# A change to a kernel

A Trainium2 kernel in Tile. Each change is traced through the code before it is run; then its result is given, and at the end why.

## The inputs

From the reference program:

~~~python
D_MODEL = 1024
BATCH = 1
SEQ = 1024
DEPTH = 1
GDN_HEAD_K = 128
GDN_HEAD_V = 128
GDN_HEADS = D_MODEL // GDN_HEAD_V
GDN_CONV = 4
GDN_CHUNK = 64
GDN_QK_DIM = GDN_HEADS * GDN_HEAD_K
GDN_V_DIM = GDN_HEADS * GDN_HEAD_V
GDN_CONV_DIM = 2 * GDN_QK_DIM + GDN_V_DIM
ATT_HEAD_DIM = 128
ATT_HEADS = D_MODEL // ATT_HEAD_DIM
ATT_KV_HEADS = 2
ATT_Q_DIM = ATT_HEADS * ATT_HEAD_DIM
ATT_KV_DIM = ATT_KV_HEADS * ATT_HEAD_DIM
IDX_HEADS = 8
IDX_DIM = 64
TOPK_MAX = 256
Q_BLOCK = 128
ROPE_THETA = 500000.0
ROPE_FRACTION = 4
D_FF = 4 * D_MODEL
EPS = 1e-6
IN_SPLITS = (GDN_CONV_DIM, GDN_V_DIM, GDN_HEADS, GDN_HEADS,
             ATT_Q_DIM, ATT_KV_DIM, ATT_KV_DIM,
             IDX_HEADS * IDX_DIM, IDX_DIM, IDX_HEADS,
             D_MODEL, D_MODEL)
IN_PROJ_DIM = (GDN_CONV_DIM + GDN_V_DIM + 2 * GDN_HEADS + ATT_Q_DIM + 2 * ATT_KV_DIM
               + IDX_HEADS * IDX_DIM + IDX_DIM + IDX_HEADS + 2 * D_MODEL)
kernel_name = "hybrid_gdn_dsa_gated_merge"
def setup_inputs(seed: int = 0) -> dict:
    key = jax.random.key(seed)
    ks = jax.random.split(key, 14)
    f32 = jnp.float32
    def gain(k, n):
        return 1.0 + 0.02 * jax.random.normal(k, (DEPTH, n), f32)
    x = jax.random.normal(ks[0], (BATCH, SEQ, D_MODEL), f32)
    norm_mix_g = gain(ks[1], D_MODEL)
    w_in = jax.random.normal(ks[2], (DEPTH, D_MODEL, IN_PROJ_DIM), f32) * D_MODEL ** -0.5
    conv_w = jax.random.normal(ks[3], (DEPTH, GDN_CONV, GDN_CONV_DIM), f32) * GDN_CONV ** -0.5
    a_log = jnp.log(jax.random.uniform(ks[4], (DEPTH, GDN_HEADS), f32, 1.0, 16.0))
    dt = jnp.exp(jax.random.uniform(ks[5], (DEPTH, GDN_HEADS), f32, math.log(1e-3), math.log(1e-1)))
    dt_bias = dt + jnp.log(-jnp.expm1(-dt))
    gdn_norm_g = gain(ks[6], GDN_HEAD_V)
    q_norm_g = gain(ks[7], ATT_HEAD_DIM)
    k_norm_g = gain(ks[8], ATT_HEAD_DIM)
    w_out = jax.random.normal(ks[9], (DEPTH, D_MODEL, D_MODEL), f32) * D_MODEL ** -0.5
    norm_mlp_g = gain(ks[10], D_MODEL)
    w_mlp_up = jax.random.normal(ks[11], (DEPTH, D_MODEL, D_FF), f32) * D_MODEL ** -0.5
    w_mlp_down = jax.random.normal(ks[12], (DEPTH, D_FF, D_MODEL), f32) * D_FF ** -0.5
    return {"x": x, "norm_mix_g": norm_mix_g, "w_in": w_in, "conv_w": conv_w,
            "a_log": a_log, "dt_bias": dt_bias, "gdn_norm_g": gdn_norm_g,
            "q_norm_g": q_norm_g, "k_norm_g": k_norm_g, "w_out": w_out,
            "norm_mlp_g": norm_mlp_g, "w_mlp_up": w_mlp_up, "w_mlp_down": w_mlp_down}
def setup_inputs(seed=0):
    import zlib
    import numpy as np
    out = dict(_drawn_inputs(seed))
    spreads = {}
    factors = {'norm_mix_g': 3.883,
     'gdn_norm_g': 8.0,
     'q_norm_g': 8.0,
     'k_norm_g': 8.0,
     'norm_mlp_g': 11.997}
    for name, (base, spread) in spreads.items():
        noise = np.random.default_rng([zlib.crc32(name.encode()), seed]).standard_normal(out[name].shape)
        drawn = base * np.exp(spread * noise) if base else spread * noise
        out[name] = __import__('jax').numpy.asarray(drawn.astype(out[name].dtype))
    for name, factor in factors.items():
        out[name] = (out[name] * factor).astype(out[name].dtype)
    return out
~~~

## The kernel

This version passes the check below. Parts that the changes do not touch are left out, as marked.

~~~python
import math
from contextlib import ExitStack
import numpy as np
import concourse.bass as bass
import concourse.tile as tile
from concourse import mybir
F32 = mybir.dt.float32
F32R = mybir.dt.float32r
BF16 = mybir.dt.bfloat16
F16 = mybir.dt.float16
I32 = mybir.dt.int32
AF = mybir.ActivationFunctionType
OP = mybir.AluOpType
AX = mybir.AxisListType
PSUM = bass.MemoryType.PSUM
DRAM = bass.MemoryType.DRAM
P = 128
S = 1024
D = 1024
NB = S // P
KT = D // P
HALF = 512
H = 8
FF = 4096
EPS = 1e-6
TOPK = 256
NEG = -1.0e30
LOW = -3.0e38
C_GK = 1024
C_GV = 2048
C_GZ = 3072
C_GA = 4096
C_GB = 4104
C_AQ = 4112
C_AK = 5136
C_AV = 5392
C_IQ = 5648
C_IK = 6160
C_IW = 6224
C_GATEA = 6232
C_GATEB = 7256
def body(tc, a, out, dbg=None):
    nc = tc.nc
    ctx = ExitStack()
    V, A, G, PE, SY = nc.vector, nc.scalar, nc.gpsimd, nc.tensor, nc.sync
    def pool(name, bufs=1, side=None, space=None):
        kw = {}
        if space is not None:
            kw["space"] = space
        elif side is not None:
            kw["side"] = side
        if space is not DRAM:
            kw["reuse_waits"] = "tile"
        es = ExitStack()
        p = es.enter_context(tc.tile_pool(name=name, bufs=bufs, **kw))
        return p, es
    def dump(name, ap):
        if dbg and name in dbg:
            SY.dma_start(dbg[name], ap)
# ... lines 60 to 66 left out
    dr, dr_es = pool("dr", space=DRAM)
    htp, ht_es = pool("htp", side="left")
    mkp, mk_es = pool("mkp", side="left")
    scp, sc_es = pool("scp", side="left")
    ident = cst.tile([P, P], F32, name="ident")
    SY.dma_start(ident, a["c_ident"])
    triu = cst.tile([P, P], F32, name="triu")
    SY.dma_start(triu, a["c_triu"])
    cmask = cst.tile([P, P], F32, name="cmask")
    SY.dma_start(cmask, a["c_mask"])
    ropeA = cst.tile([P, 2, NB, 32], F32, name="ropeA")
    SY.dma_start(ropeA, a["c_ropea"])
    ropeI = cst.tile([P, 2, NB, 16], F32, name="ropeI")
    SY.dma_start(ropeI, a["c_ropei"])
    xinit = cst.tile([P, 8, 32], F32, name="xinit")
    SY.dma_start(xinit, a["c_xinit"])
    ones = cst.tile([P, P], F32, name="ones")
    G.memset(ones, 1.0)
    NV = 96 + 8 + 8 + 1
    vecs = cst.tile([P, NV], F32, name="vecs")
    qng = cst.tile([P, P], F32, name="qng")
    kng = cst.tile([P, P], F32, name="kng")
    SY.dma_start(qng, a["q_norm_g"].to_broadcast([P, P]))
    SY.dma_start(kng, a["k_norm_g"].to_broadcast([P, P]))
    dtb = cst.tile([P, H], F32, name="dtb")
    alg = cst.tile([P, H], F32, name="alg")
    SY.dma_start(dtb, a["dt_bias"].to_broadcast([P, H]))
    SY.dma_start(alg, a["a_log"].to_broadcast([P, H]))
    ht_hi = [[htp.tile([P, HALF], F32R, name=f"hh{k}_{h}") for h in range(2)] for k in range(KT)]
    ht_lo = [[htp.tile([P, HALF], F32R, name=f"hl{k}_{h}") for h in range(2)] for k in range(KT)]
    def rsq(pl, dst, src, n, tag):
        t = pl.tile([P, n], F32, name=tag + "t")
        V.tensor_scalar(dst.bitcast(I32), src.bitcast(I32), -0.5, float(0x5F3759DF), op0=OP.mult, op1=OP.add)
        for _ in range(3):
            V.scalar_tensor_tensor(t, dst, -0.5, src, op0=OP.mult, op1=OP.mult)
            V.tensor_tensor(t, t, dst, op=OP.mult)
            V.scalar_tensor_tensor(dst, t, 1.5, dst, op0=OP.add, op1=OP.mult)
    def split(hi, lo, src, eng=None):
        A.activation(hi, src, AF.Copy)
        V.tensor_tensor(lo, src, hi.bitcast(F32), op=OP.subtract)
    def wunit(wp, pieces, width, zero=False):
        raw = wp.tile([P, KT, width], F32, name="wraw")
        if zero:
            G.memset(raw, 0.0)
        for dst, src, n in pieces:
            SY.dma_start(raw[:, :, dst:dst + n], w_in[:, src:src + n].rearrange("(k p) c -> p k c", p=P))
        hi = wp.tile([P, KT, width], F32R, name="whi")
        lo = wp.tile([P, KT, width], F32R, name="wlo")
        split(hi, lo, raw)
        return hi, lo
    def mm_c(ps, wh, wl, c0, half):
        n = 0
        for k in range(KT):
            h_, l_ = wh[:, k, c0:c0 + P], wl[:, k, c0:c0 + P]
            for l, r in ((h_, ht_hi[k][half]), (h_, ht_lo[k][half]), (l_, ht_hi[k][half])):
                PE.matmul(ps, l, r, start=n == 0, stop=n == 3 * KT - 1)
                n += 1
    def mm_t(ps, wh, wl, tb):
        half, o = tb // 4, (tb % 4) * P
        n = 0
        for k in range(KT):
            h_, l_ = ht_hi[k][half][:, o:o + P], ht_lo[k][half][:, o:o + P]
            for l, r in ((h_, wh[:, k, :]), (h_, wl[:, k, :]), (l_, wh[:, k, :])):
                PE.matmul(ps, l, r, start=n == 0, stop=n == 3 * KT - 1)
                n += 1
    def norm_stats(pl, xs, n):
        ss = pl.tile([P, n], F32, name="nss")
        for i, xt in enumerate(xs):
            junk = pl.tile([P, D], F32, name="njunk")
            A.activation(junk, xt, AF.Square, accum_out=ss[:, i:i + 1])
        ms = pl.tile([P, n], F32, name="nms")
        V.tensor_scalar(ms, ss, 1.0 / D, EPS, op0=OP.mult, op1=OP.add)
        r = pl.tile([P, n], F32, name="nr")
        rsq(pl, r, ms, n, "n")
        return r
    def norm_transpose(pl, pp, xs, r, gcol, hi, lo, tag):
        ys = []
        for i, xt in enumerate(xs):
            y = pl.tile([P, D], F32, name="nys", bufs=5)
            V.tensor_scalar(y, xt, r[:, i:i + 1], None, op0=OP.mult)
            ys.append(y)
        for k in range(KT):
            ps = pp.tile([P, 4, P], F32, name=tag)
            for i in range(4):
                PE.transpose(ps[:, i, :], ys[i][:, k * P:(k + 1) * P], ident)
            pf = ps.rearrange("p a b -> p (a b)")
            A.activation(hi[k], pf, AF.Copy, scale=vecs[:, gcol + k:gcol + k + 1])
            V.scalar_tensor_tensor(lo[k], pf, vecs[:, gcol + k:gcol + k + 1], hi[k].bitcast(F32),
                                   op0=OP.mult, op1=OP.subtract)
    wp, wp_es = pool("wp1", side="right")
    n1, n1_es = pool("n1", side="right")
    pd, pd_es = pool("pd", bufs=3, space=PSUM)
    p1, p1_es = pool("p1", bufs=2, space=PSUM)
    vrow = n1.tile([P, P], F32, name="vrow")
# ... lines 161 to 164 left out
    pv = p1.tile([P, 4, P], F32, name="tp")
    PE.transpose(pv[:, 0, :NV], vrow[:NV, :], ident[:NV, :NV])
    V.tensor_copy(vecs, pv[:, 0, :NV])
    g025 = cst.tile([P, 1], F32, name="g025")
    V.tensor_scalar(g025, vecs[:, 112:113], 0.25, None, op0=OP.mult)
    for half in range(2):
        xs = []
        for i in range(4):
            tb = half * 4 + i
            xt = n1.tile([P, D], F32, name="nx", bufs=5)
# ... lines 175 to 177 left out
        norm_transpose(n1, p1, xs, r, 96, [ht_hi[k][half] for k in range(KT)],
                       [ht_lo[k][half] for k in range(KT)], "tp")
    n1_es.close()
    ix, ix_es = pool("ix", side="right")
    ps_, ps_es = pool("ps_", bufs=1, space=PSUM)
    wh, wl = wunit(wp, [(0, C_GA, 8), (8, C_GB, 8), (16, C_IW, 8), (64, C_IK, 64)], P, zero=True)
    misc = ix.tile([P, S], F32, name="misc")
    for half in range(2):
        ps = pd.tile([P, HALF], F32, name="dd")
        mm_c(ps, wh, wl, 0, half)
        A.activation(misc[:, half * HALF:(half + 1) * HALF], ps, AF.Copy)
    mt = ix.tile([P, NB, P], F32, name="mt")
    for half in range(2):
        ps = p1.tile([P, 4, P], F32, name="tp")
# ... lines 192 to 194 left out
    def rope(pl, v, tab, nb, b0, heads, hd, tag):
        w = 2 * hd
        sw = pl.tile([P, nb, heads, w], F32, name=tag + "s")
        c_ = tab[:, 0, b0:b0 + nb, :]
        s_ = tab[:, 1, b0:b0 + nb, :]
        for hh in range(heads):
            V.tensor_tensor(sw[:, :, hh, 0:hd], v[:, :, hh, hd:w], s_[:, :, 0:hd], op=OP.mult)
            V.tensor_tensor(sw[:, :, hh, hd:w], v[:, :, hh, 0:hd], s_[:, :, hd:w], op=OP.mult)
            V.tensor_tensor(v[:, :, hh, 0:w], v[:, :, hh, 0:w], c_, op=OP.mult)
            V.tensor_tensor(v[:, :, hh, 0:w], v[:, :, hh, 0:w], sw[:, :, hh, :], op=OP.add)
    ikv = mt[:, :, 64:128].rearrange("p b (o d) -> p b o d", o=1)
    rope(ix, ikv, ropeI, NB, 0, 1, 8, "ri")
    khh = ix.tile([P, NB, P], F32R, name="khh")
    kll = ix.tile([P, NB, P], F32R, name="kll")
# ... lines 209 to 212 left out
    for nm, src in (("ikh", khh), ("ikl", kll)):
        t = ix.tile([P, S], F32R, name=nm)
        for half in range(2):
            ps = p1.tile([P, 4, P], F32, name="tp")
# ... lines 217 to 220 left out
    iw = cst.tile([P, NB, H], F32, name="iw")
    V.tensor_scalar(iw, mt[:, :, 16:24], float(8 ** -0.5 * 64 ** -0.5), None, op0=OP.mult)
    def col(name):
        return cst.tile([P, NB, H], F32, name=name)
    c64 = lambda t: t.rearrange("p b h -> p (b h)")
    gx, gt, gu, gl_, gd = (col(n) for n in ("gx", "gt", "gu", "gl_", "gd"))
    aexp = cst.tile([P, H], F32, name="aexp")
# ... lines 228 to 230 left out
    A.activation(gt, gt, AF.Exp, scale=-1.0)
    V.tensor_scalar(gu, gt, 1.0, None, op0=OP.add)
    A.activation(gl_, gu, AF.Ln)
    V.tensor_scalar(gd, gu, -1.0, None, op0=OP.add)
    V.tensor_tensor(gt, gt, gd, op=OP.subtract)
    V.reciprocal(gu, gu)
    V.tensor_tensor(gt, gt, gu, op=OP.mult)
    V.tensor_tensor(gl_, gl_, gt, op=OP.add)
    V.scalar_tensor_tensor(gl_, gx, 0.0, gl_, op0=OP.max, op1=OP.add)
# ... lines 240 to 242 left out
    V.tensor_scalar(beta, beta, 1.0, None, op0=OP.add)
    V.reciprocal(beta, beta)
    pg = p1.tile([P, 4, P], F32, name="tp")
# ... lines 246 to 256 left out
    scores = {qb: scp.tile([P, (qb + 1) * P], F32, name=f"sc{qb}") for qb in range(2, NB)}
    for u in range(2):
        wh, wl = wunit(wp, [(0, C_IQ + u * 256, 256)], 256)
        q = ix.tile([P, 6, 4, 64], F32, name="iq")
        for t2 in range(3):
            ps = pd.tile([P, 2, 256], F32, name="dd")
# ... lines 263 to 266 left out
        qs = ix.tile([P, 6, 4, P], F32R, name="iqs")
        for t2 in range(3):
            s_ = slice(2 * t2, 2 * t2 + 2)
            A.activation(qs[:, s_, :, 0:64], q[:, s_], AF.Copy)
            V.tensor_tensor(qs[:, s_, :, 64:128], q[:, s_], qs[:, s_, :, 0:64].bitcast(F32), op=OP.subtract)
        for qb in range(2, NB):
            n = (qb + 1) * P
            ps = p1.tile([P, 4, P], F32, name="tp")
            for i in range(4):
                PE.transpose(ps[:, i, :], qs[:, qb - 2, i, :].bitcast(F32), ident)
            qt = ix.tile([P, 4, P], F32R, name="iqt", bufs=2)
            A.activation(qt, ps, AF.Copy)
            for i in range(4):
                hd = 4 * u + i
                pq = ps_.tile([P, S], F32, name="sq")
# ... lines 282 to 285 left out
                rl = ix.tile([P, S], F32, name="irl", bufs=2)
# ... lines 287 to 296 left out
    ps_es.close()
    ix_es.close()
    wp_es.close()
    masks = {qb: mkp.tile([P, (qb + 1) * P], BF16, name=f"mk{qb}") for qb in range(NB)}
    def topk():
        thr = scp.tile([P, 6], F32, name="thr")
        cand = scp.tile([P, 6], F32, name="cand")
        cnt = scp.tile([P, 6], F32, name="cnt")
        tmp = scp.tile([P, 6], I32, name="tki")
        junk = scp.tile([P, S], F16, name="tkeq")
        V.memset(cand, 0.0)
        for bit in range(31, -1, -1):
            if bit < 31:
                V.tensor_scalar(cand.bitcast(I32), thr.bitcast(I32), 1 << bit, None, op0=OP.bitwise_xor)
            for qb in range(2, NB):
                V.tensor_scalar(junk[:, :(qb + 1) * P], scores[qb], cand[:, qb - 2:qb - 1], None,
                                op0=OP.is_ge, op1=OP.add, accum_out=cnt[:, qb - 2:qb - 1])
            if bit == 31:
                V.tensor_scalar(thr.bitcast(I32), cnt, float(TOPK), -1.0, op0=OP.is_ge, op1=OP.add)
            else:
                V.tensor_scalar(tmp, cnt, float(TOPK), float(1 << bit), op0=OP.is_ge, op1=OP.mult)
                V.tensor_tensor(thr.bitcast(I32), thr.bitcast(I32), tmp, op=OP.bitwise_xor)
            yield
        need = scp.tile([P, 6], F32, name="need")
        for qb in range(2, NB):
# ... lines 322 to 324 left out
        for qb in range(2, NB):
            n = (qb + 1) * P
            th = thr[:, qb - 2:qb - 1]
            eq = scp.tile([P, S], F16, name="tkeq")
            cum = scp.tile([P, S], F16, name="tkcm")
# ... lines 330 to 337 left out
    for qb in range(2):
# ... lines 339 to 341 left out
    tk = topk()
    def tk_step(n):
        for _ in range(n):
            next(tk, None)
    p1_es.close()
    pd_es.close()
    OG = dr.tile([H, P, S], F32, name="OG")
    ZA = [dr.tile([NB, 4, 32, 32], F32, name=f"ZA{h}") for h in range(H)]
    ZU = [dr.tile([NB * 4, 8, 4, 32], F32, name=f"ZU{h}") for h in range(H)]
    wp, wp_es = pool("wp2", bufs=2, side="right")
    gp, gp_es = pool("gp", side="right")
    pd, pd_es = pool("pd2", bufs=3, space=PSUM)
    pt, pt_es = pool("pt2", bufs=2, space=PSUM)
    pc, pc_es = pool("pc2", bufs=2, space=PSUM)
    po, po_es = pool("po2", bufs=1, space=PSUM)
    blk = lambda t, b: t[:, b * P:(b + 1) * P]
    def conv_silu2(ct, name, bufs):
        wh, wl = wunit(wp, [(0, ct * P, P)], P)
        u = gp.tile([P, 3 + S], F32, name="cu", bufs=2)
        G.memset(u[:, 0:3], 0.0)
        for half in range(2):
            ps = pd.tile([P, HALF], F32, name="dd")
            mm_c(ps, wh, wl, 0, half)
            A.activation(u[:, 3 + half * HALF:3 + (half + 1) * HALF], ps, AF.Copy)
        cw = [vecs[:, j * 24 + ct:j * 24 + ct + 1] for j in range(4)]
        o = gp.tile([P, S], F32, name=name, bufs=bufs)
        A.activation(o, u[:, 0:S], AF.Copy, scale=cw[0])
        for j in range(1, 4):
            V.scalar_tensor_tensor(o, u[:, j:j + S], cw[j], o, op0=OP.mult, op1=OP.add)
        A.activation(u[:, 0:S], o, AF.Tanh, scale=0.5)
        V.scalar_tensor_tensor(o, u[:, 0:S], 1.0, o, op0=OP.add, op1=OP.mult)
        return o
    def head(h):
        kt = conv_silu2(8 + h, "kt", 2)
        kd = gp.tile([P, NB, P], F32, name="kd", bufs=2)
        es = gp.tile([P, NB, P], F32, name="es", bufs=2)
        er = gp.tile([P, S], F32, name="er", bufs=1)
        am = gp.tile([P, NB, P], F32, name="am", bufs=1)
        kss = gp.tile([P, NB], F32, name="kss", bufs=2)
        grams = []
        for half in range(2):
            ps = pt.tile([P, 4, P], F32, name="tt")
            for i in range(4):
                PE.transpose(ps[:, i, :], blk(kt, half * 4 + i), ident)
            for i in range(4):
                b = half * 4 + i
                junk = gp.tile([P, P], BF16, name="gj")
                A.activation(junk, ps[:, i, :], AF.Square, accum_out=kss[:, b:b + 1])
                A.activation(kd[:, b, :], ps[:, i, :], AF.Copy, scale=egd[:, b, h:h + 1])
            ps = pt.tile([P, 4, P], F32, name="tt")
# ... lines 392 to 400 left out
        rk = gp.tile([P, NB], F32, name="rk", bufs=2)
        ke = gp.tile([P, NB], F32, name="ke", bufs=2)
        V.tensor_scalar(ke, kss, 4 * EPS, None, op0=OP.add)
        rsq(gp, rk, ke, NB, "rk")
        ck = gp.tile([P, NB], F32, name="ck", bufs=2)
        av = gp.tile([P, NB], F32, name="av", bufs=2)
        nb_ = gp.tile([P, NB], F32, name="nb", bufs=2)
        V.tensor_tensor(av, rk, beta[:, :, h], op=OP.mult)
        V.tensor_tensor(ck, rk, av, op=OP.mult)
        V.tensor_scalar(av, av, 0.5, None, op0=OP.mult)
        V.scalar_tensor_tensor(nb_, ck, -1.0, eg[:, :, h], op0=OP.mult, op1=OP.mult)
        for half in range(2):
            ps = pt.tile([P, 4, P], F32, name="tt")
# ... lines 414 to 423 left out
        sa = gp.tile([P, 32, 32], F32, name="t4", bufs=1)
        for r in range(4):
            SY.dma_start(sa[32 * r:32 * r + 32], ZA[h].rearrange("n q r c -> (n q) r c"))
        sx = gp.tile([P, 8, 32], F32, name="sx", bufs=1)
        stmp = gp.tile([P, 8, 32], F32, name="stmp", bufs=1)
        V.tensor_copy(sx, xinit)
        for j in range(31):
            w, m = j // 4 + 1, 31 - j
            V.tensor_tensor(stmp[:, :w, :m], sx[:, :w, j:j + 1].to_broadcast([P, w, m]),
                            sa[:, j + 1:, j][:, None, :].to_broadcast([P, w, m]), op=OP.mult)
            V.tensor_tensor(sx[:, :w, j + 1:], sx[:, :w, j + 1:], stmp[:, :w, :m], op=OP.subtract)
        for r in range(4):
            SY.dma_start(ZU[h][:, :, r, :], sx[32 * r:32 * r + 32])
        um = gp.tile([P, NB, P], F32, name="um", bufs=2)
        G.memset(um, 0.0)
        ud = gp.tile([P, NB, 32], F32, name="stmp", bufs=1)
        td = gp.tile([P, NB, 32], F32, name="td", bufs=1)
# ... lines 441 to 445 left out
        t64 = gp.tile([64, NB, 64], F32, name="t64", bufs=1)
# ... lines 447 to 449 left out
        ys = gp.tile([P, NB, 32], F32, name="sx", bufs=1)
        yp = pt.tile([P, NB, 32], F32, name="tt")
        for p_ in range(2):
# ... lines 453 to 456 left out
        for p_ in range(2):
            lo_ = slice(64 * p_, 64 * p_ + 32)
            A.activation(ys[lo_], yp[lo_], AF.Copy)
        xp = pt.tile([P, NB, 32], F32, name="tt")
        for p_ in range(2):
# ... lines 462 to 468 left out
        for p_ in range(2):
# ... lines 470 to 472 left out
        y6 = gp.tile([64, NB, 64], F32, name="y6", bufs=1)
        yp = pt.tile([P, NB, 64], F32, name="tt")
# ... lines 475 to 478 left out
        xp = pt.tile([P, NB, 64], F32, name="tt")
# ... lines 480 to 482 left out
        qt = conv_silu2(h, "qt", 2)
        qss = gp.tile([P, NB], F32, name="qss", bufs=2)
        aq = es
        for half in range(2):
            hs = slice(half * 4, half * 4 + 4)
            ps = pt.tile([P, 4, P], F32, name="tt")
            for i in range(4):
                PE.transpose(ps[:, i, :], blk(qt, half * 4 + i), ident)
            for i in range(4):
                b = half * 4 + i
                junk = gp.tile([P, P], BF16, name="gj")
                A.activation(junk, ps[:, i, :], AF.Square, accum_out=qss[:, b:b + 1])
            ps = pt.tile([P, 4, P], F32, name="tt")
# ... lines 496 to 501 left out
        V.tensor_tensor(qt, qt, er, op=OP.mult)
        vt = conv_silu2(16 + h, "t4", 1)
        vv = gp.tile([P, NB, P], F32, name="vv", bufs=2)
        for half in range(2):
            ps = pt.tile([P, 4, P], F32, name="tt")
# ... lines 507 to 512 left out
        oss = gp.tile([P, NB], F32, name="oss", bufs=2)
        st = None
        for b in range(NB):
            if b:
                p_ks = pc.tile([P, P], F32, name="cc")
                PE.matmul(p_ks, blk(kt, b), st, start=True, stop=True)
                p_o = po.tile([P, P], F32, name="oo")
                PE.matmul(p_o, blk(qt, b), st, start=True, stop=False)
                r = gp.tile([P, P], F32, name="sr", bufs=2)
                V.scalar_tensor_tensor(r, p_ks, nb_[:, b:b + 1], vv[:, b, :], op0=OP.mult, op1=OP.add)
            else:
                p_o = po.tile([P, P], F32, name="oo")
                r = vv[:, b, :]
            p_v = pc.tile([P, P], F32, name="cc")
            PE.matmul(p_v, um[:, b, :], r, start=True, stop=True)
            vn = gp.tile([P, P], F32, name="svn", bufs=2)
            A.activation(vn, p_v, AF.Copy)
            if b < NB - 1:
                p_s = pc.tile([P, P], F32, name="cc")
                PE.matmul(p_s, kd[:, b, :], vn, start=True, stop=True)
                sn = gp.tile([P, P], F32, name="sst", bufs=3)
# ... lines 534 to 540 left out
            junk = gp.tile([P, P], BF16, name="gj")
            A.activation(junk, p_o, AF.Square, accum_out=oss[:, b:b + 1])
        fo = gp.tile([P, NB], F32, name="fo", bufs=2)
        fe = gp.tile([P, NB], F32, name="fe", bufs=2)
# ... lines 545 to 549 left out
        og = gp.tile([P, S], F32, name="t4", bufs=1)
        for half in range(2):
            ps = pt.tile([P, 4, P], F32, name="tt")
# ... lines 553 to 561 left out
    for es in (po_es, pc_es, pt_es, pd_es, gp_es, wp_es):
        es.close()
    QD = dr.tile([S, H * P], F32, name="QD")
    OA = dr.tile([H, P, S], F32, name="OA")
    M1 = dr.tile([H, P, S], F32, name="M1")
    SG = dr.tile([H, P, S], F32, name="SG")
    ka, ka_es = pool("ka", side="right")
    wp, wp_es = pool("wp3", bufs=2, side="right")
    ap, ap_es = pool("ap", side="right")
    pd, pd_es = pool("pd3", bufs=4, space=PSUM)
    p1, p1_es = pool("p13", bufs=2, space=PSUM)
    kTh = [ka.tile([P, S], F32R, name=f"kTh{g}") for g in range(2)]
    kTl = [ka.tile([P, S], F32R, name=f"kTl{g}") for g in range(2)]
    vh = ka.tile([P, NB, 256], F32R, name="vh")
    vl = ka.tile([P, NB, 256], F32R, name="vl")
    def proj_t(c0):
        wh, wl = wunit(wp, [(0, c0, 256)], 256)
        t = ap.tile([P, NB, 256], F32, name="pj", bufs=2)
        for t2 in range(4):
            ps = pd.tile([P, 2, 256], F32, name="dd")
            for j in range(2):
                mm_t(ps[:, j, :], wh, wl, 2 * t2 + j)
            A.activation(t[:, 2 * t2:2 * t2 + 2, :], ps, AF.Copy)
        return t
    def norm_rope(t, gain):
        v = t.rearrange("p b (h d) -> p b h d", h=2)
        ss = ap.tile([P, NB, 2], F32, name="hss", bufs=2)
        for b in range(NB):
            for hh in range(2):
                junk = ap.tile([P, P], BF16, name="hj")
                A.activation(junk, v[:, b, hh, :], AF.Square, accum_out=ss[:, b, hh:hh + 1])
        sf = ss.rearrange("p b h -> p (b h)")
        V.tensor_scalar(sf, sf, 1.0 / P, EPS, op0=OP.mult, op1=OP.add)
        r = ap.tile([P, NB, 2], F32, name="hr", bufs=2)
        rsq(ap, r.rearrange("p b h -> p (b h)"), sf, 16, "hr")
        for b in range(NB):
            for hh in range(2):
                V.scalar_tensor_tensor(v[:, b, hh, :], v[:, b, hh, :], r[:, b, hh:hh + 1], gain,
                                       op0=OP.mult, op1=OP.mult)
        rope(ap, v, ropeA, NB, 0, 2, 16, "ra")
    t = proj_t(C_AK)
    norm_rope(t, kng)
    for g in range(2):
        for half in range(2):
            ps = p1.tile([P, 4, P], F32, name="tp")
            for i in range(4):
                PE.transpose(ps[:, i, :], t[:, half * 4 + i, g * P:(g + 1) * P], ident)
            hs = slice(half * HALF, (half + 1) * HALF)
            split(kTh[g][:, hs], kTl[g][:, hs], ps.rearrange("p a b -> p (a b)"))
    t = proj_t(C_AV)
    for b in range(0, NB, 4):
        split(vh[:, b:b + 4, :], vl[:, b:b + 4, :], t[:, b:b + 4, :])
    for u in range(4):
        t = proj_t(C_AQ + u * 256)
        norm_rope(t, qng)
        SY.dma_start(QD.rearrange("(b p) c -> p b c", p=P)[:, :, u * 256:(u + 1) * 256], t)
    for es in (p1_es, pd_es, ap_es, wp_es):
        es.close()
    wp, wp_es = pool("wp4", bufs=2, side="right")
    ap, ap_es = pool("ap4", side="right")
    pd, pd_es = pool("pd4", bufs=3, space=PSUM)
    pS, pS_es = pool("pS4", bufs=2, space=PSUM)
    pT, pT_es = pool("pT4", bufs=2, space=PSUM)
    pO, pO_es = pool("pO4", bufs=1, space=PSUM)
    def attend(qb, g):
        n = (qb + 1) * P
        ql = ap.tile([P, 4, P], F32, name="ql", bufs=2)
        SY.dma_start(ql, QD[qb * P:(qb + 1) * P, g * HALF:(g + 1) * HALF].rearrange("p (h d) -> p h d", h=4))
        ps = pT.tile([P, 4, P], F32, name="pt")
        for i in range(4):
            PE.transpose(ps[:, i, :], ql[:, i, :], ident)
        qh = ap.tile([P, 4, P], F32R, name="qh", bufs=2)
        qlo = ap.tile([P, 4, P], F32R, name="qlo", bufs=2)
        split(qh, qlo, ps)
        pr = []
        for i in range(4):
            pi = ap.tile([P, S], F32, name="pr", bufs=6)
            mx = ap.tile([P, 2], F32, name="mx", bufs=4)
            for c, c0 in enumerate(range(0, n, HALF)):
                c1 = min(n, c0 + HALF)
                s_ = pS.tile([P, HALF], F32, name="s")[:, :c1 - c0]
                PE.matmul(s_, qh[:, i, :], kTh[g][:, c0:c1], start=True, stop=False)
                PE.matmul(s_, qh[:, i, :], kTl[g][:, c0:c1], start=False, stop=False)
                PE.matmul(s_, qlo[:, i, :], kTh[g][:, c0:c1], start=False, stop=True)
                V.tensor_tensor_reduce(out=pi[:, c0:c1], in0=s_, in1=masks[qb][:, c0:c1], op0=OP.add, op1=OP.max,
                                       scale=P ** -0.5, scalar=LOW, accum_out=mx[:, c:c + 1])
            nm = ap.tile([P, 2], F32, name="nm", bufs=4)
            V.tensor_scalar(nm[:, 0:1], mx[:, 0:1], mx[:, 1:2] if n > HALF else mx[:, 0:1], -1.0,
                            op0=OP.max, op1=OP.mult)
            A.activation(pi[:, :n], pi[:, :n], AF.Exp, bias=nm[:, 0:1], accum_out=nm[:, 1:2])
            V.reciprocal(mx[:, 0:1], nm[:, 1:2])
            V.tensor_scalar(pi[:, :n], pi[:, :n], mx[:, 0:1], None, op0=OP.mult)
            pr.append(pi)
        o_ = pO.tile([P, 4, P], F32, name="o")
        of = o_.rearrange("p a b -> p (a b)")
        for kb in range(qb + 1):
            ps = pT.tile([P, 4, P], F32, name="pt")
            for i in range(4):
                PE.transpose(ps[:, i, :], pr[i][:, kb * P:(kb + 1) * P], ident)
            ph = ap.tile([P, HALF], F32R, name="ph", bufs=2)
            pl = ap.tile([P, HALF], F32R, name="pl", bufs=2)
            split(ph, pl, ps.rearrange("p a b -> p (a b)"))
            gs = slice(g * P, (g + 1) * P)
            PE.matmul(of, vh[:, kb, gs], ph, start=kb == 0, stop=False)
            PE.matmul(of, vh[:, kb, gs], pl, start=False, stop=False)
            PE.matmul(of, vl[:, kb, gs], ph, start=False, stop=kb == qb)
        oa = ap.tile([P, 4, P], F32, name="oa", bufs=2)
        A.activation(oa, o_, AF.Copy)
        SY.dma_start(OA[4 * g:4 * g + 4, :, qb * P:(qb + 1) * P].rearrange("h p c -> p h c"), oa)
    def gates(h):
        def tiles(c0):
            wh, wl = wunit(wp, [(0, c0 + h * P, P)], P)
            for half in range(2):
                ps = pd.tile([P, HALF], F32, name="dd")
                mm_c(ps, wh, wl, 0, half)
                th = ap.tile([P, HALF], F32, name="gth", bufs=2)
                A.activation(th, ps, AF.Tanh, scale=0.5)
                yield half, slice(half * HALF, (half + 1) * HALF), ps, th
        zz = ap.tile([P, S], F32, name="gz", bufs=1)
        og = ap.tile([P, S], F32, name="gog", bufs=1)
        SY.dma_start(og, OG[h])
        for half, hs, ps, th in tiles(C_GZ):
            V.scalar_tensor_tensor(zz[:, hs], th, 1.0, ps, op0=OP.add, op1=OP.mult)
            V.tensor_tensor(zz[:, hs], zz[:, hs], og[:, hs], op=OP.mult)
        for half, hs, ps, th in tiles(C_GATEA):
            V.scalar_tensor_tensor(zz[:, hs], th, 1.0, zz[:, hs], op0=OP.add, op1=OP.mult)
        SY.dma_start(M1[h], zz)
        for half, hs, ps, th in tiles(C_GATEB):
            V.tensor_scalar(th, th, 1.0, 0.5, op0=OP.add, op1=OP.mult)
            SY.dma_start(SG[h][:, hs], th)
    for qb in range(NB):
# ... lines 693 to 695 left out
    if dbg and "OA" in dbg:
        for h in range(H):
            t = ap.tile([P, S], F32, name="gz")
            SY.dma_start(t, OA[h])
            SY.dma_start(dbg["OA"][h], t)
    for es in (pO_es, pT_es, pS_es, pd_es, ap_es, wp_es, ka_es, mk_es, ht_es):
# ... lines 702 to 706 left out
    p1, p1_es = pool("p15", bufs=2, space=PSUM)
    pd, pd_es = pool("pd5", bufs=4, space=PSUM)
    woh, wol = [], []
    for k in range(KT):
        raw = wo.tile([P, D], F32, name="wor", bufs=2)
        SY.dma_start(raw, w_out[k * P:(k + 1) * P, :])
        woh.append(wo.tile([P, D], F32R, name=f"woh{k}"))
        wol.append(wo.tile([P, D], F32R, name=f"wol{k}"))
        split(woh[k], wol[k], raw)
    x1 = [xp.tile([P, D], F32, name=f"x1_{b}") for b in range(NB)]
    h2h, h2l = {}, {}
    def merge_out(tb):
        ts = slice(tb * P, (tb + 1) * P)
        SY.dma_start(x1[tb], x[ts, :])
        tiles = []
        for nm, src in (("mo", OA), ("ms", SG), ("mm", M1)):
            t = wo.tile([P, H, P], F32, name=nm, bufs=1)
            SY.dma_start(t, src[:, :, ts].rearrange("h p c -> p h c"))
            tiles.append(t)
        o_, s_, m_ = tiles
        V.tensor_tensor(o_, o_, s_, op=OP.mult)
        V.tensor_tensor(o_, o_, m_, op=OP.add)
        mh = wo.tile([P, H, P], F32R, name="mh", bufs=2)
        ml = wo.tile([P, H, P], F32R, name="ml", bufs=2)
        split(mh, ml, o_)
        for c in range(2):
            cs = slice(c * HALF, (c + 1) * HALF)
            ps = pd.tile([P, HALF], F32, name="dd")
# ... lines 735 to 740 left out
    def norm2(half, tmp, pp):
        for k in range(KT):
            h2h[k, half] = h2p[half].tile([P, HALF], F32R, name=f"h2h{k}_{half}")
            h2l[k, half] = h2p[half].tile([P, HALF], F32R, name=f"h2l{k}_{half}")
        xs = x1[half * 4:half * 4 + 4]
        r = norm_stats(tmp, xs, 4)
        norm_transpose(tmp, pp, xs, r, 104, [h2h[k, half] for k in range(KT)],
                       [h2l[k, half] for k in range(KT)], "tp")
# ... lines 749 to 765 left out
    FC = 4
    for fc in range(FF // (FC * P)):
        hid = {}
        for f in range(FC):
            f0 = (fc * FC + f) * P
            raw = mp.tile([P, KT, P], F32, name="ur", bufs=2)
            SY.dma_start(raw, w_up[:, f0:f0 + P].rearrange("(k p) c -> p k c", p=P))
            uh = mp.tile([P, KT, P], F32R, name="uh", bufs=2)
            ul = mp.tile([P, KT, P], F32R, name="ul", bufs=2)
            split(uh, ul, raw)
            for half in range(2):
                ps = pu.tile([P, HALF], F32, name="up")
# ... lines 778 to 782 left out
                rl = mp.tile([P, HALF], F32, name="rl", bufs=2)
                A.activation(rl, ps, AF.Relu)
                A.activation(rl, rl, AF.Square)
                hh_ = mp.tile([P, HALF], F32R, name="hidh", bufs=10)
                hl_ = mp.tile([P, HALF], F32R, name="hidl", bufs=10)
                split(hh_, hl_, rl)
                hid[f, half] = (hh_, hl_)
        for c in range(2):
            cs = slice(c * HALF, (c + 1) * HALF)
            dw = []
            for f in range(FC):
                f0 = (fc * FC + f) * P
                raw = mp.tile([P, HALF], F32, name="dr", bufs=3)
                SY.dma_start(raw, w_down[f0:f0 + P, cs])
                dh = mp.tile([P, HALF], F32R, name="dh", bufs=6)
                dl = mp.tile([P, HALF], F32R, name="dl", bufs=6)
                split(dh, dl, raw)
                dw.append((dh, dl))
            for tb in range(NB):
                half, o0 = tb // 4, (tb % 4) * P
                ps = pw.tile([P, HALF], F32, name="dn")
# ... lines 804 to 813 left out
    for es in (pw_es, pu_es, mp_es, h2b_es, h2a_es, xp_es, dr_es, cst_es):
        es.close()
def constants():
    c = {}
    c["c_ident"] = np.eye(P, dtype=np.float32)
# ... lines 819 to 821 left out
    fa = [float.fromhex(s) for s in (
        "0x1.0p+0", "0x1.c2ef76p-2", "0x1.8d275ep-3", "0x1.5dc95ap-4", "0x1.341190p-5", "0x1.0f5386p-6",
        "0x1.ddee9cp-8", "0x1.a4ee40p-9", "0x1.72ba44p-10", "0x1.46831ap-11", "0x1.1f91f0p-12",
        "0x1.fa8b84p-14", "0x1.be2188p-15", "0x1.88ec22p-16", "0x1.5a0f4ep-17", "0x1.30c94ep-18")]
    def table(f):
        ang = np.arange(S, dtype=np.float32)[:, None] * np.array(f, np.float32)[None, :]
        cs, sn = np.cos(ang), np.sin(ang)
        t = np.stack([np.concatenate([cs, cs], 1), np.concatenate([-sn, sn], 1)]).astype(np.float32)
        return np.ascontiguousarray(t.reshape(2, NB, P, -1).transpose(2, 0, 1, 3))
# ... lines 831 to 838 left out
_INS = ["x", "norm_mix_g", "w_in", "conv_w", "a_log", "dt_bias", "gdn_norm_g", "q_norm_g", "k_norm_g",
        "w_out", "norm_mlp_g", "w_mlp_up", "w_mlp_down"]
def kernel(**inputs):
# ... lines 842 to 847 left out
    for n, v in host.items():
        v = np.ascontiguousarray(v)
        arrays[f"in_{n}_dram"] = v
        aps[n] = nc.dram_tensor(f"in_{n}_dram", v.shape, mybir.dt.from_np(v.dtype), kind="ExternalInput").ap()
    o = nc.dram_tensor("out_0_dram", (1, S, D), F32, kind="ExternalOutput").ap()
# ... lines 853 to 857 left out
~~~

## The check

Each version is built for the chip and then run in the instruction-level simulator with its race detector on. The run must end, and the outputs must be finite and agree with the reference within bounds. A version can fail by a data race, a semaphore race, a deadlock, NaN or inf, wrong values, a read of memory that it has not written, or a refusal by the build. The simulator fills memory that was never written with NaN and refuses most reads of bytes that still belong to an earlier tile. Tile gives a tile its slot at its first write; tiles of one tag take their slots in the order in which the code first writes them, while other ready work may be reordered; a deadlock over slots is found when the kernel is built.

## Change 1, to the kernel above

~~~diff
--- before.py
+++ after.py
@@ -25,7 +25,8 @@
 EPS = 1e-6
 TOPK = 256
 NEG = -1.0e30
-LOW = -3.0e38
+LOW = -1.0e38
+BIG = 3.0e38
 C_GK = 1024
 C_GV = 2048
 C_GZ = 3072
@@ -104,8 +105,8 @@
     def split(hi, lo, src, eng=None):
         A.activation(hi, src, AF.Copy)
         V.tensor_tensor(lo, src, hi.bitcast(F32), op=OP.subtract)
-    def wunit(wp, pieces, width, zero=False):
-        raw = wp.tile([P, KT, width], F32, name="wraw")
+    def wunit(wp, pieces, width, zero=False, rb=2):
+        raw = wp.tile([P, KT, width], F32, name="wraw", bufs=rb)
         if zero:
             G.memset(raw, 0.0)
         for dst, src, n in pieces:
@@ -153,7 +154,7 @@
             A.activation(hi[k], pf, AF.Copy, scale=vecs[:, gcol + k:gcol + k + 1])
             V.scalar_tensor_tensor(lo[k], pf, vecs[:, gcol + k:gcol + k + 1], hi[k].bitcast(F32),
                                    op0=OP.mult, op1=OP.subtract)
-    wp, wp_es = pool("wp1", side="right")
+    wp, wp_es = pool("wp1", bufs=2, side="right")
     n1, n1_es = pool("n1", side="right")
     pd, pd_es = pool("pd", bufs=3, space=PSUM)
     p1, p1_es = pool("p1", bufs=2, space=PSUM)
@@ -178,9 +179,12 @@
         norm_transpose(n1, p1, xs, r, 96, [ht_hi[k][half] for k in range(KT)],
                        [ht_lo[k][half] for k in range(KT)], "tp")
     n1_es.close()
+    QD = dr.tile([S, H * P], F32, name="QD")
+    KD = dr.tile([S, 2 * P], F32, name="KD")
+    VD = dr.tile([S, 2 * P], F32, name="VD")
     ix, ix_es = pool("ix", side="right")
     ps_, ps_es = pool("ps_", bufs=1, space=PSUM)
-    wh, wl = wunit(wp, [(0, C_GA, 8), (8, C_GB, 8), (16, C_IW, 8), (64, C_IK, 64)], P, zero=True)
+    wh, wl = wunit(wp, [(0, C_GA, 8), (8, C_GB, 8), (16, C_IW, 8), (64, C_IK, 64)], P, zero=True, rb=1)
     misc = ix.tile([P, S], F32, name="misc")
     for half in range(2):
         ps = pd.tile([P, HALF], F32, name="dd")
@@ -204,8 +208,8 @@
             V.tensor_tensor(v[:, :, hh, 0:w], v[:, :, hh, 0:w], sw[:, :, hh, :], op=OP.add)
     ikv = mt[:, :, 64:128].rearrange("p b (o d) -> p b o d", o=1)
     rope(ix, ikv, ropeI, NB, 0, 1, 8, "ri")
-    khh = ix.tile([P, NB, P], F32R, name="khh")
-    kll = ix.tile([P, NB, P], F32R, name="kll")
+    khh = ix.tile([P, NB, P], F32R, name="irl", bufs=2)
+    kll = ix.tile([P, NB, P], F32R, name="misc")
     for o in (0, 64):
         A.activation(khh[:, :, o:o + 64], mt[:, :, 64:128], AF.Copy)
         V.tensor_tensor(kll[:, :, o:o + 64], mt[:, :, 64:128], khh[:, :, o:o + 64].bitcast(F32), op=OP.subtract)
@@ -256,7 +260,7 @@
     dump("beta", beta)
     scores = {qb: scp.tile([P, (qb + 1) * P], F32, name=f"sc{qb}") for qb in range(2, NB)}
     for u in range(2):
-        wh, wl = wunit(wp, [(0, C_IQ + u * 256, 256)], 256)
+        wh, wl = wunit(wp, [(0, C_IQ + u * 256, 256)], 256, rb=1)
         q = ix.tile([P, 6, 4, 64], F32, name="iq")
         for t2 in range(3):
             ps = pd.tile([P, 2, 256], F32, name="dd")
@@ -264,16 +268,16 @@
                 mm_t(ps[:, j, :], wh, wl, 2 + 2 * t2 + j)
             A.activation(q[:, 2 * t2:2 * t2 + 2].rearrange("p b h d -> p b (h d)"), ps, AF.Copy)
         rope(ix, q, ropeI, 6, 2, 4, 8, "rq")
-        qs = ix.tile([P, 6, 4, P], F32R, name="iqs")
-        for t2 in range(3):
-            s_ = slice(2 * t2, 2 * t2 + 2)
-            A.activation(qs[:, s_, :, 0:64], q[:, s_], AF.Copy)
-            V.tensor_tensor(qs[:, s_, :, 64:128], q[:, s_], qs[:, s_, :, 0:64].bitcast(F32), op=OP.subtract)
         for qb in range(2, NB):
             n = (qb + 1) * P
+            if qb % 2 == 0:
+                qs = ix.tile([P, 2, 4, P], F32R, name="iqs", bufs=1)
+                s_ = slice(qb - 2, qb)
+                A.activation(qs[:, :, :, 0:64], q[:, s_], AF.Copy)
+                V.tensor_tensor(qs[:, :, :, 64:128], q[:, s_], qs[:, :, :, 0:64].bitcast(F32), op=OP.subtract)
             ps = p1.tile([P, 4, P], F32, name="tp")
             for i in range(4):
-                PE.transpose(ps[:, i, :], qs[:, qb - 2, i, :].bitcast(F32), ident)
+                PE.transpose(ps[:, i, :], qs[:, qb % 2, i, :].bitcast(F32), ident)
             qt = ix.tile([P, 4, P], F32R, name="iqt", bufs=2)
             A.activation(qt, ps, AF.Copy)
             for i in range(4):
@@ -294,6 +298,40 @@
                 G.affine_select(scores[qb][:, n - P:], scores[qb][:, n - P:], pattern=[[-1, P]],
                                 compare_op=OP.is_ge, fill=LOW, base=0, channel_multiplier=1)
                 dump(f"score{qb}", scores[qb])
+    def proj_t(c0):
+        wh, wl = wunit(wp, [(0, c0, 256)], 256, rb=1)
+        t = ix.tile([P, NB, 256], F32, name="pj", bufs=2)
+        for t2 in range(4):
+            ps = pd.tile([P, 2, 256], F32, name="dd")
+            for j in range(2):
+                mm_t(ps[:, j, :], wh, wl, 2 * t2 + j)
+            A.activation(t[:, 2 * t2:2 * t2 + 2, :], ps, AF.Copy)
+        return t
+    def norm_rope(t, gain):
+        v = t.rearrange("p b (h d) -> p b h d", h=2)
+        ss = ix.tile([P, NB, 2], F32, name="hss", bufs=2)
+        for b in range(NB):
+            for hh in range(2):
+                junk = ix.tile([P, P], BF16, name="hj")
+                A.activation(junk, v[:, b, hh, :], AF.Square, accum_out=ss[:, b, hh:hh + 1])
+        sf = ss.rearrange("p b h -> p (b h)")
+        V.tensor_scalar(sf, sf, 1.0 / P, EPS, op0=OP.mult, op1=OP.add)
+        r = ix.tile([P, NB, 2], F32, name="hr", bufs=2)
+        rsq(ix, r.rearrange("p b h -> p (b h)"), sf, 16, "hr")
+        for b in range(NB):
+            for hh in range(2):
+                V.scalar_tensor_tensor(v[:, b, hh, :], v[:, b, hh, :], r[:, b, hh:hh + 1], gain,
+                                       op0=OP.mult, op1=OP.mult)
+        rope(ix, v, ropeA, NB, 0, 2, 16, "ra")
+    t = proj_t(C_AK)
+    norm_rope(t, kng)
+    SY.dma_start(KD.rearrange("(b p) c -> p b c", p=P), t)
+    t = proj_t(C_AV)
+    SY.dma_start(VD.rearrange("(b p) c -> p b c", p=P), t)
+    for u in range(4):
+        t = proj_t(C_AQ + u * 256)
+        norm_rope(t, qng)
+        SY.dma_start(QD.rearrange("(b p) c -> p b c", p=P)[:, :, u * 256:(u + 1) * 256], t)
     ps_es.close()
     ix_es.close()
     wp_es.close()
@@ -303,20 +341,56 @@
         cand = scp.tile([P, 6], F32, name="cand")
         cnt = scp.tile([P, 6], F32, name="cnt")
         tmp = scp.tile([P, 6], I32, name="tki")
-        junk = scp.tile([P, S], F16, name="tkeq")
+        chains = [(slice(0, 4), None), (slice(4, 5), 6), (slice(5, 6), 7)]
         V.memset(cand, 0.0)
         for bit in range(31, -1, -1):
-            if bit < 31:
-                V.tensor_scalar(cand.bitcast(I32), thr.bitcast(I32), 1 << bit, None, op0=OP.bitwise_xor)
-            for qb in range(2, NB):
-                V.tensor_scalar(junk[:, :(qb + 1) * P], scores[qb], cand[:, qb - 2:qb - 1], None,
-                                op0=OP.is_ge, op1=OP.add, accum_out=cnt[:, qb - 2:qb - 1])
-            if bit == 31:
-                V.tensor_scalar(thr.bitcast(I32), cnt, float(TOPK), -1.0, op0=OP.is_ge, op1=OP.add)
-            else:
-                V.tensor_scalar(tmp, cnt, float(TOPK), float(1 << bit), op0=OP.is_ge, op1=OP.mult)
-                V.tensor_tensor(thr.bitcast(I32), thr.bitcast(I32), tmp, op=OP.bitwise_xor)
+            for cs, act in chains:
+                if bit < 31:
+                    V.tensor_scalar(cand[:, cs].bitcast(I32), thr[:, cs].bitcast(I32), 1 << bit, None,
+                                    op0=OP.bitwise_xor)
+                if act is None:
+                    for qb in range(2, 6):
+                        junk = scp.tile([P, S], F16, name="tkeq")
+                        V.tensor_scalar(junk[:, :(qb + 1) * P], scores[qb], cand[:, qb - 2:qb - 1], None,
+                                        op0=OP.is_ge, op1=OP.add, accum_out=cnt[:, qb - 2:qb - 1])
+                    lim, cmp = float(TOPK), OP.is_ge
+                else:
+                    n = (act + 1) * P
+                    junk = scp.tile([P, S], F16, name="tkcm")
+                    A.activation(junk[:, :n], scores[act], AF.Sign, scale=-1.0, bias=cand[:, cs],
+                                 accum_out=cnt[:, cs])
+                    lim, cmp = float(n - 2 * TOPK), OP.is_le
+                if bit == 31:
+                    V.tensor_scalar(thr[:, cs].bitcast(I32), cnt[:, cs], lim, -1.0, op0=cmp, op1=OP.add)
+                else:
+                    V.tensor_scalar(tmp[:, cs], cnt[:, cs], lim, float(1 << bit), op0=cmp, op1=OP.mult)
+                    V.tensor_tensor(thr[:, cs].bitcast(I32), thr[:, cs].bitcast(I32), tmp[:, cs],
+                                    op=OP.bitwise_xor)
             yield
+        nxt = scp.tile([P, 2, 2], F32, name="nxt")
+        for qb in (6, 7):
+            n = (qb + 1) * P
+            c = qb - 2
+            junk = scp.tile([P, S], F16, name="tkeq")
+            V.tensor_scalar(junk[:, :n], scores[qb], thr[:, c:c + 1], None,
+                            op0=OP.is_gt, op1=OP.add, accum_out=cnt[:, c:c + 1])
+            yield
+            for p_, c0 in enumerate((0, HALF)):
+                c1 = min(n, c0 + HALF)
+                big = scp.tile([P, HALF], F32, name="tkcm")
+                V.tensor_scalar(big[:, :c1 - c0], scores[qb][:, c0:c1], thr[:, c:c + 1], BIG,
+                                op0=OP.is_le, op1=OP.mult)
+                V.tensor_tensor_reduce(out=big[:, :c1 - c0], in0=scores[qb][:, c0:c1], in1=big[:, :c1 - c0],
+                                       op0=OP.add, op1=OP.min, scale=1.0, scalar=BIG,
+                                       accum_out=nxt[:, p_, c - 4:c - 3])
+            yield
+        V.tensor_tensor(nxt[:, 0], nxt[:, 0], nxt[:, 1], op=OP.min)
+        nxt = nxt[:, 0]
+        tm, ti, ni = tmp[:, 4:6], thr[:, 4:6].bitcast(I32), nxt.bitcast(I32)
+        V.tensor_scalar(tm, cnt[:, 4:6], float(TOPK), -1.0, op0=OP.is_ge, op1=OP.mult)
+        V.tensor_tensor(ni, ni, ti, op=OP.bitwise_xor)
+        V.tensor_tensor(ni, ni, tm, op=OP.bitwise_and)
+        V.tensor_tensor(ti, ti, ni, op=OP.bitwise_xor)
         need = scp.tile([P, 6], F32, name="need")
         for qb in range(2, NB):
             V.tensor_scalar(junk[:, :(qb + 1) * P], scores[qb], thr[:, qb - 2:qb - 1], None,
@@ -426,12 +500,12 @@
             SY.dma_start(sa[32 * r:32 * r + 32], ZA[h].rearrange("n q r c -> (n q) r c"))
         sx = gp.tile([P, 8, 32], F32, name="sx", bufs=1)
         stmp = gp.tile([P, 8, 32], F32, name="stmp", bufs=1)
-        V.tensor_copy(sx, xinit)
+        G.tensor_copy(sx, xinit)
         for j in range(31):
             w, m = j // 4 + 1, 31 - j
-            V.tensor_tensor(stmp[:, :w, :m], sx[:, :w, j:j + 1].to_broadcast([P, w, m]),
+            G.tensor_tensor(stmp[:, :w, :m], sx[:, :w, j:j + 1].to_broadcast([P, w, m]),
                             sa[:, j + 1:, j][:, None, :].to_broadcast([P, w, m]), op=OP.mult)
-            V.tensor_tensor(sx[:, :w, j + 1:], sx[:, :w, j + 1:], stmp[:, :w, :m], op=OP.subtract)
+            G.tensor_tensor(sx[:, :w, j + 1:], sx[:, :w, j + 1:], stmp[:, :w, :m], op=OP.subtract)
         for r in range(4):
             SY.dma_start(ZU[h][:, :, r, :], sx[32 * r:32 * r + 32])
         um = gp.tile([P, NB, P], F32, name="um", bufs=2)
@@ -499,7 +573,7 @@
             V.tensor_tensor(aq[:, hs, :], ps, es[:, hs, :], op=OP.mult)
             G.affine_select(aq[:, hs, :], aq[:, hs, :], pattern=[[0, 4], [1, P]], compare_op=OP.is_ge,
                             fill=0.0, base=0, channel_multiplier=-1)
-        V.tensor_tensor(qt, qt, er, op=OP.mult)
+        G.tensor_tensor(qt, qt, er, op=OP.mult)
         vt = conv_silu2(16 + h, "t4", 1)
         vv = gp.tile([P, NB, P], F32, name="vv", bufs=2)
         for half in range(2):
@@ -559,70 +633,33 @@
         tk_step(4)
     tk_step(100)
     sc_es.close()
-    for es in (po_es, pc_es, pt_es, pd_es, gp_es, wp_es):
+    for es in (po_es, pc_es, pt_es, gp_es):
         es.close()
-    QD = dr.tile([S, H * P], F32, name="QD")
     OA = dr.tile([H, P, S], F32, name="OA")
     M1 = dr.tile([H, P, S], F32, name="M1")
     SG = dr.tile([H, P, S], F32, name="SG")
     ka, ka_es = pool("ka", side="right")
-    wp, wp_es = pool("wp3", bufs=2, side="right")
-    ap, ap_es = pool("ap", side="right")
-    pd, pd_es = pool("pd3", bufs=4, space=PSUM)
-    p1, p1_es = pool("p13", bufs=2, space=PSUM)
+    ap, ap_es = pool("ap4", side="right")
+    pS, pS_es = pool("pS4", bufs=2, space=PSUM)
+    pT, pT_es = pool("pT4", bufs=2, space=PSUM)
+    pO, pO_es = pool("pO4", bufs=1, space=PSUM)
     kTh = [ka.tile([P, S], F32R, name=f"kTh{g}") for g in range(2)]
     kTl = [ka.tile([P, S], F32R, name=f"kTl{g}") for g in range(2)]
     vh = ka.tile([P, NB, 256], F32R, name="vh")
     vl = ka.tile([P, NB, 256], F32R, name="vl")
-    def proj_t(c0):
-        wh, wl = wunit(wp, [(0, c0, 256)], 256)
-        t = ap.tile([P, NB, 256], F32, name="pj", bufs=2)
-        for t2 in range(4):
-            ps = pd.tile([P, 2, 256], F32, name="dd")
-            for j in range(2):
-                mm_t(ps[:, j, :], wh, wl, 2 * t2 + j)
-            A.activation(t[:, 2 * t2:2 * t2 + 2, :], ps, AF.Copy)
-        return t
-    def norm_rope(t, gain):
-        v = t.rearrange("p b (h d) -> p b h d", h=2)
-        ss = ap.tile([P, NB, 2], F32, name="hss", bufs=2)
-        for b in range(NB):
-            for hh in range(2):
-                junk = ap.tile([P, P], BF16, name="hj")
-                A.activation(junk, v[:, b, hh, :], AF.Square, accum_out=ss[:, b, hh:hh + 1])
-        sf = ss.rearrange("p b h -> p (b h)")
-        V.tensor_scalar(sf, sf, 1.0 / P, EPS, op0=OP.mult, op1=OP.add)
-        r = ap.tile([P, NB, 2], F32, name="hr", bufs=2)
-        rsq(ap, r.rearrange("p b h -> p (b h)"), sf, 16, "hr")
-        for b in range(NB):
-            for hh in range(2):
-                V.scalar_tensor_tensor(v[:, b, hh, :], v[:, b, hh, :], r[:, b, hh:hh + 1], gain,
-                                       op0=OP.mult, op1=OP.mult)
-        rope(ap, v, ropeA, NB, 0, 2, 16, "ra")
-    t = proj_t(C_AK)
-    norm_rope(t, kng)
-    for g in range(2):
-        for half in range(2):
-            ps = p1.tile([P, 4, P], F32, name="tp")
-            for i in range(4):
-                PE.transpose(ps[:, i, :], t[:, half * 4 + i, g * P:(g + 1) * P], ident)
+    for half in range(2):
+        bs = slice(half * 4, half * 4 + 4)
+        t = ap.tile([P, 4, 256], F32, name="kld", bufs=2)
+        SY.dma_start(t, KD.rearrange("(b p) c -> p b c", p=P)[:, bs, :])
+        for g in range(2):
+            ps = pT.tile([P, 4, P], F32, name="pt")
+            for i in range(4):
+                PE.transpose(ps[:, i, :], t[:, i, g * P:(g + 1) * P], ident)
             hs = slice(half * HALF, (half + 1) * HALF)
             split(kTh[g][:, hs], kTl[g][:, hs], ps.rearrange("p a b -> p (a b)"))
-    t = proj_t(C_AV)
-    for b in range(0, NB, 4):
-        split(vh[:, b:b + 4, :], vl[:, b:b + 4, :], t[:, b:b + 4, :])
-    for u in range(4):
-        t = proj_t(C_AQ + u * 256)
-        norm_rope(t, qng)
-        SY.dma_start(QD.rearrange("(b p) c -> p b c", p=P)[:, :, u * 256:(u + 1) * 256], t)
-    for es in (p1_es, pd_es, ap_es, wp_es):
-        es.close()
-    wp, wp_es = pool("wp4", bufs=2, side="right")
-    ap, ap_es = pool("ap4", side="right")
-    pd, pd_es = pool("pd4", bufs=3, space=PSUM)
-    pS, pS_es = pool("pS4", bufs=2, space=PSUM)
-    pT, pT_es = pool("pT4", bufs=2, space=PSUM)
-    pO, pO_es = pool("pO4", bufs=1, space=PSUM)
+        t = ap.tile([P, 4, 256], F32, name="kld", bufs=2)
+        SY.dma_start(t, VD.rearrange("(b p) c -> p b c", p=P)[:, bs, :])
+        split(vh[:, bs, :], vl[:, bs, :], t)
     def attend(qb, g):
         n = (qb + 1) * P
         ql = ap.tile([P, 4, P], F32, name="ql", bufs=2)
@@ -698,7 +735,7 @@
             t = ap.tile([P, S], F32, name="gz")
             SY.dma_start(t, OA[h])
             SY.dma_start(dbg["OA"][h], t)
-    for es in (pO_es, pT_es, pS_es, pd_es, ap_es, wp_es, ka_es, mk_es, ht_es):
+    for es in (pO_es, pT_es, pS_es, pd_es, ap_es, ka_es, wp_es, mk_es, ht_es):
         es.close()
     xp, xp_es = pool("xp", side="left")
     h2p = [None, None]
~~~

### Trace

1. The diff in order.
 - `LOW` becomes -1e38; `BIG = 3.0e38` is new.
 - `wunit` gains `rb`, the buffer count of tag `wraw`; pool `wp1` goes to `bufs=2`.
 - `QD`, `KD`, `VD` are DRAM tiles made before `ix` opens.
 - `khh` moves to tag `irl`, `kll` to tag `misc`; `iqs` shrinks to two blocks.
 - `proj_t` and `norm_rope` move into the `ix` phase, with K and V sent to DRAM.
 - `topk` splits into three chains, two counting on ScalarE, plus a correction through `nxt`.
 - The substitution loop and `qt*er` move to GpSimd.
 - `wp2` and `pd2` stay open through attention; K/V reload through `kld`; close order changes.

2. Tags `misc` and `irl`. `misc` is [P,1024] F32, 4096 B; `kll` [P,8,128] F32R is 4096 B. Could `kll` overwrite `misc` early? Its first write reads `mt[:, :, 64:128]`, whose transposes from `misc` precede it. No printed line reads `misc` later; lines 192 to 194 are left out. `khh` takes one of two `irl` slots; the first `rl` takes the other, and the second waits for `khh`'s transposes into `ikh`, which need no `rl`. No cycle.

3. `iqs`, [P,2,4,128]. At qb=2, `s_`=0:2 is written, and `qb % 2`=0 reads block 2; qb=3 reads index 1. At qb=4, `s_`=2:4 in a new tile that waits for qb=3's transposes. At qb=6, 4:6; qb=7 reads index 1. Indices match the old `qb - 2`.

4. Moved projections. `ps_` is [P,1024] F32, two banks; 3 + 2 + 2 = 7 banks. Each `dd` tile [P,2,256] is one 2 KiB bank with two groups in sequence. Does j=1's `start` damage j=0? It clears written-bits, not data, and group 0 has finished all 24 matmuls; the Trainium skill's PSUM page says only bits are cleared. Closed. In `wp1` every call has `rb=1`, so `wraw` has one consistent size.

5. DRAM hand-over. `KD` is written whole by one DMA and read in halves; `QD` by four disjoint 256-column DMAs. `ql` reads rows qb*128 and columns g*512, all written by u=0..3. The dependency runs through Tile's tracked tiles, so completion is waited for. Blocks `bs` 0:4 and 4:8 match `hs` 0:512 and 512:1024.

6. Does the first phase fit? `cst` printed: about 10080 B with `beta`, `eg`, `egd`; `htp` 32×2048 = 65536; `mkp` 36×256 = 9216; `scp` scores 33×512 = 16896, plus 4096 and about 192; `wp1` 8192 + 16384 + 16384 = 40960. `ix`: 4096+4096+512+8192+8192+6144+1536+4096+4096+16384+256+320+2048 = 59968. Sum 206944 against about 208 KiB. It fits by about 6 KB before the left-out lines.

7. Attention phase: 10080 + 65536 + 9216; `wp2` six slots of 4096 = 24576; `ka` 16384 + 16384 = 32768. `ap`: `ql`, `qh`, `qlo`, `ph`, `pl`, `oa`, `gth` at 4096 each = 28672, `pr` 24576, `gz`, `gog` 8192, `kld` 8192, `mx`/`nm` 256 = 69888. Sum 212064, leaving about 800 B before unseen `cst` columns of 256 B each. It is tight, and the limit is stated only approximately; the printed lines show no overflow. PSUM is 3+2+2+1 = 8 banks exactly.

8. Pool nesting. On the right, `wp` lies below `gp`; `gp` closes, then `ka` and `ap` open, and closing is `ap`, `ka`, `wp`. PSUM closes `po`, `pc`, `pt` above `pd`, later `pO`, `pT`, `pS`, `pd`. Both are last-in first-out. `gates` calls `wunit` at width P, the same slot size as `conv_silu2`.

9. GpSimd operands. `sx`, `xinit`, `stmp`, `sa`, `qt`, `er` are all SBUF, so the ban on PSUM is not met. Each step reads the same partitions it wrote; Tile tracks the dependencies. At j=0: w=1, m=31; j=16: w=5, m=15; j=30: w=8, m=1. Shapes agree.

10. ScalarE counts. `Sign` with `scale=-1.0` and bias `cand` gives lt - gt. The test `<= n - 512` becomes 2gt + eq >= 512. Does a tie move the threshold? Let v be the true 256th score, gt(v) <= 255. If 2gt+eq >= 512 at v, the search ends at v. Otherwise it ends at a float just below v, where gt >= 256. For any u above v, ge <= 255, so 2gt+eq <= 510 and it is rejected. So the result is v or just under it.

11. The correction. `cnt` is recounted with `is_gt`. `tm` is `is_ge` times -1: all ones if gt >= 256, else 0. Is that inverted relative to bit 31's `-1.0` with `OP.add`? Here `op1=OP.mult`, so the mask is set exactly when a move is needed, and `ti ^= (ni ^ ti) & tm` yields `nxt`. For gt <= 255 nothing changes. Correct.

12. `nxt` values. `big` is 3e38 where score <= thr, else 0; score plus `big` keeps eligible scores exact, and masked entries give -1e38 + 3e38 = 2e38, finite. That is likely why `LOW` rose: at -3e38 they would give 0, which the `min` could take. Columns: qb=6 writes index 0, qb=7 index 1, for p_=0 and 1; all four are written before the `min`. At qb=6 the second part is 384 wide.

13. Could a candidate be inf or NaN in `Sign`? With thr=0, bit 30 gives 2.0; if accepted, 0x60000000 is 3.7e19 and is rejected; the inf exponent needs every exponent bit accepted. Rows of qb=6 and 7 have at least 769 causal keys, so thr never reaches the masked value. cand - LOW stays near 1e38, finite.

14. First writes in `topk`: `cand` by memset; `thr[:, cs]` at bit 31 for every chain; `tmp` at bit 30. `junk` in the `need` loop is now the last `tkeq` tile, from qb=7; only `tkcm` tiles follow it before `need`, so its slot is still its own. The later `eq` tile waits for it. `tkcm` is 2048 B in both shapes.

15. `LOW` in `attend` seeds a maximum; masked values are near -1e30 times a scale, above -1e38. The extra yields finish under `tk_step(100)`. `masks` are written before attention; their left-out lines are not guessed.

16. Weighing: no fault follows from the printed lines. The riskiest new access is the moved threshold search, closed by `op0=OP.is_ge, op1=OP.mult` with the two xors. The leading residual risk is SBUF space in attention, about 800 B before unseen constants, then the left-out readers of `misc`. The forecast is a pass.

Verdict before the run: it passes the check (chance of passing: 77 in 100).

### Result

The version passed the check.

## Why change 1 passed

A near version deadlocked:

~~~text
DeadlockException: Deadlock detected!
Tile tkeq_9252 (needed by I-9253, InstTensorScalarPtr from kernel.py::380) is waiting for a slot of tag 'tkeq' (without tag= or offset=, a tile's tag is its name) of pool 'scp' (bufs=1); all of that tag's slots are held by tkeq_9250.
Tile whi_9905 (needed by I-9907, InstActivation from kernel.py::105) is waiting for a slot of tag 'whi' (without tag= or offset=, a tile's tag is its name) of pool 'wp2' (bufs=2); all of that tag's slots are held by whi_9601, whi_9664.
[cut]
~~~

From that version to this one:

~~~diff
--- before.py
+++ after.py
@@ -26,5 +26,6 @@
 TOPK = 256
 NEG = -1.0e30
-LOW = -3.0e38
+LOW = -1.0e38
+BIG = 3.0e38
 C_GK = 1024
 C_GV = 2048
@@ -377,9 +378,9 @@
             for p_, c0 in enumerate((0, HALF)):
                 c1 = min(n, c0 + HALF)
-                big = scp.tile([P, HALF], F32, name="tkeq")
-                V.tensor_scalar(big[:, :c1 - c0], scores[qb][:, c0:c1], thr[:, c:c + 1], -LOW,
+                big = scp.tile([P, HALF], F32, name="tkcm")
+                V.tensor_scalar(big[:, :c1 - c0], scores[qb][:, c0:c1], thr[:, c:c + 1], BIG,
                                 op0=OP.is_le, op1=OP.mult)
                 V.tensor_tensor_reduce(out=big[:, :c1 - c0], in0=scores[qb][:, c0:c1], in1=big[:, :c1 - c0],
-                                       op0=OP.add, op1=OP.min, scale=1.0, scalar=-LOW,
+                                       op0=OP.add, op1=OP.min, scale=1.0, scalar=BIG,
                                        accum_out=nxt[:, p_, c - 4:c - 3])
             yield
~~~

The place most likely to break was tag `tkeq` in pool `scp`, opened with the default `bufs=1`. After the correction code, the `need` loop still writes `junk[:, :(qb + 1) * P]`. That name then refers to the `tkeq` tile made for qb=7, so this tile keeps the only slot until `need` is done. Here no other `tkeq` tile is first written in between, because the line reads `big = scp.tile([P, HALF], F32, name="tkcm")`. Each `big` can take the `tkcm` slot once the previous `tkcm` tile is finished, and `eq` asks for `tkeq` only after `need`.

In the near version `big` was named `tkeq`. The message has `tkeq_9252`, needed by an InstTensorScalarPtr, waiting for the slot held by `tkeq_9250`. These are likely the first `big` of qb=7 and that qb's `junk`. `big` waits for `junk` to be released, `junk` is released after the `need` loop, that loop reads `thr`, and `thr` comes through `nxt` from `big`: a cycle. The waiting `whi_9905` is likely a follow-on.

The rule decides the case: a slot is given at first write and held until the tile's last access. The message shows the wait; the late reuse of `junk` is in the code. A build deadlock yields no program.

On a chip. No chip run of this version is shown, and a pass in the simulator leaves that open.

The trace in hindsight. Step 14 decided it: "only `tkcm` tiles follow it before `need`, so its slot is still its own", and the later `eq` waits for it. In the near version `big` was a `tkeq` tile that came before `need`, and its wait for that slot could not be satisfied, although step 16 ranked the threshold search as the riskiest place instead.

Step 4 is false in "so `wraw` has one consistent size": the first `wp1` call has width 128 (4096 B) and the others 256 (8192 B); only the buffer count is the same, and the slot takes the larger.

The pass settles the space doubts of steps 6 and 7, and those of steps 2 and 15, which rested partly on left-out lines.

To carry over. When a scratch tile is given an existing tag in a one-buffer pool, check whether an older tile of that tag is still used later through its Python name, and whether that later use depends on the new tile.
